# A change to a kernel

A Trainium2 kernel in Tile for eight cores. Each change is traced through the code before it is run; then its result is given, and at the end why.

## The inputs

From the reference program:

~~~python
D_MODEL = 2048
BATCH = 1
SEQ = 256
DEPTH = 2
POOL_WINDOWS = (2, 4, 8, 16)
N_POOL_GROUPS = len(POOL_WINDOWS)
POOL_GROUP_DIM = D_MODEL // N_POOL_GROUPS
HEAD_DIM = 128
N_HEADS = D_MODEL // HEAD_DIM
DILATED_BRANCHES = ((128, 1), (512, 4), (2048, 16))
ATTN_BLOCK = 128
D_FF = 128 * ((8 * D_MODEL // 3 + 127) // 128)
CONV_WIDTH = 3
N_A_LAYERS = DEPTH // 2
N_B_LAYERS = DEPTH - N_A_LAYERS
DEEPNORM_ALPHA = (2.0 * DEPTH) ** 0.25
DEEPNORM_BETA = (8.0 * DEPTH) ** -0.25
LN_EPS = 1e-5
NEG_INF = -1e30
kernel_name = "yoco_pool_dilated_attn_convffn_deepnorm"
_drawn_inputs = setup_float32
def setup_float32(seed: int = 0) -> dict:
    key = jax.random.key(0)
    ks = jax.random.split(key, 20)
    f32 = jnp.float32
    D, G, C, F = D_MODEL, N_POOL_GROUPS, POOL_GROUP_DIM, D_FF
    def nrm(k, shape, scale):
        return jax.random.normal(k, shape, f32) * scale
    return {
        "x": nrm(ks[0], (BATCH, SEQ, D), 1.0),
        "pool_w_in": nrm(ks[1], (N_A_LAYERS, D, D), D ** -0.5),
        "pool_w_grp": nrm(ks[2], (N_A_LAYERS, G, C, C), C ** -0.5),
        "pool_scale": 1.0 + nrm(ks[3], (N_A_LAYERS, D), 0.1),
        "pool_w_out": nrm(ks[4], (N_A_LAYERS, D, D), D ** -0.5 * DEEPNORM_BETA),
        "attn_w_q": nrm(ks[5], (N_B_LAYERS, D, D), D ** -0.5),
        "attn_w_o": nrm(ks[6], (N_B_LAYERS, D, D), D ** -0.5 * DEEPNORM_BETA),
        "shared_w_k": nrm(ks[7], (D, D), D ** -0.5),
        "shared_w_v": nrm(ks[8], (D, D), D ** -0.5 * DEEPNORM_BETA),
        "ffn_w_up": nrm(ks[9], (DEPTH, D, 2 * F), D ** -0.5 * DEEPNORM_BETA),
        "ffn_conv_w": nrm(ks[10], (DEPTH, CONV_WIDTH, 2 * F), CONV_WIDTH ** -0.5),
        "ffn_conv_b": nrm(ks[11], (DEPTH, 2 * F), 0.02),
        "ffn_w_down": nrm(ks[12], (DEPTH, F, D), F ** -0.5 * DEEPNORM_BETA),
        "ln1_g": 1.0 + nrm(ks[13], (DEPTH, D), 0.02),
        "ln1_b": nrm(ks[14], (DEPTH, D), 0.02),
        "ln2_g": 1.0 + nrm(ks[15], (DEPTH, D), 0.02),
        "ln2_b": nrm(ks[16], (DEPTH, D), 0.02),
    }
def setup_float32(seed=0):
    import zlib
    import numpy as np
    out = dict(_drawn_inputs(seed))
    spreads = {}
    factors = {'ffn_conv_b': 8.0}
    for name, (base, spread) in spreads.items():
        noise = np.random.default_rng([zlib.crc32(name.encode()), seed]).standard_normal(out[name].shape)
        drawn = base * np.exp(spread * noise) if base else spread * noise
        out[name] = __import__('jax').numpy.asarray(drawn.astype(out[name].dtype))
    for name, factor in factors.items():
        out[name] = (out[name] * factor).astype(out[name].dtype)
    return out
def setup_inputs():
    return {k: jnp.asarray(v).astype(jnp.bfloat16) for k, v in setup_float32(0).items()}
~~~

## The kernel

This version passes the check below.

~~~python
import numpy as np
import ml_dtypes
from concourse import bass, mybir
from concourse.replica_groups import get_cc_xor_peer_info
BF = mybir.dt.bfloat16
F32 = mybir.dt.float32
I32 = mybir.dt.int32
A = mybir.AluOpType
ACTF = mybir.ActivationFunctionType
ALPHA = float(4.0 ** 0.25)
EPS = 1e-5
FS = 688
NPAIR = 6
GROUPS = [list(range(8))]
def input_shard_spec():
    e8 = ("core_a", "core_b", "hbm")
    g4 = ("core_a", "core_b")
    return {
        "pool_w_in": (None, None, e8),
        "pool_w_grp": (None, g4, None, "hbm"),
        "pool_scale": (None, e8),
        "pool_w_out": (None, e8, None),
        "attn_w_q": (None, None, e8),
        "attn_w_o": (None, e8, None),
        "shared_w_k": (None, e8),
        "shared_w_v": (None, e8),
        "ffn_w_down": (None, e8, None),
    }
def _consts():
    bf = ml_dtypes.bfloat16
    i = np.arange(128)
    ident = np.eye(128)
    sel = (i[:, None] % 16 == np.arange(16)[None, :]).astype(np.float64)
    ones = np.full((128, 128), 1.0 / 2048)
    q, k = i[:, None], i[None, :]
    cd = (q >= k) * (1.0 + ((q - k) % 4 == 0) + ((q - k) % 16 == 0))
    dist = 128 + q - k
    cp = (dist <= 128) * 1.0 + (dist % 4 == 0) + (dist % 16 == 0)
    logc = lambda c: np.where(c > 0, np.log(np.maximum(c, 1.0)), -1e30)
    base = np.concatenate([ident, sel, ones], axis=1).astype(bf)
    masks = np.concatenate([logc(cp), logc(cd)], axis=1).astype(np.float32)
    pools = []
    for w in (2, 4, 8, 16):
        s, t = i[:, None], i[None, :]
        win = (s <= t) & (s > t - w)
        cntA = np.minimum(i + 1, w)
        m0 = win - cntA[None, :] * (s == t)
        m1 = win - w * (s == t)
        mp = ((s - 128) > t - w) * 1.0
        rc = np.stack([1.0 / cntA, np.full(128, 1.0 / w)], axis=1).astype(np.float32)
        pools.append(np.concatenate([m0.astype(bf), np.ascontiguousarray(rc).view(bf), mp.astype(bf), m1.astype(bf)], axis=1))
    place = np.concatenate([np.zeros((128, 112)), sel, np.zeros((128, 112))], axis=1).astype(bf)
    mean = np.ascontiguousarray((i[:, None] % 16 == i[None, :] % 16).astype(np.float32) / 2048).view(bf)
    rows = [(i[:, None] == r0 + 8 * n + i[None, :] // 16).astype(bf) for r0 in (80, 112) for n in range(2)]
    return base, masks, np.stack(pools), np.concatenate([place, mean] + rows, axis=1)
def kernel(tc, ins, outs):
    nc = tc.nc
    base_np, masks_np, pool_np, fin_np = _consts()
    base_d = nc.inline_tensor(base_np, name="cbase")
    pool_d = nc.inline_tensor(pool_np, name="cpool")
    fin_d = nc.inline_tensor(fin_np, name="cfin")
    masks_d = nc.inline_tensor(masks_np, name="cmask")
    x = ins["x"]
    out = outs[0]
    import contextlib
    es = contextlib.ExitStack()
    with es:
        es.enter_context(tc.manual_schedule(engines={
            mybir.EngineType.PE, mybir.EngineType.Activation, mybir.EngineType.DVE,
            mybir.EngineType.Pool, mybir.EngineType.SP}))
        cst = es.enter_context(tc.sbuf_pool(name="cst", bufs=1))
        wts = es.enter_context(tc.sbuf_pool(name="wts", bufs=1))
        wk = es.enter_context(tc.sbuf_pool(name="wk", bufs=2))
        early_cm = tc.sbuf_pool(name="early", bufs=1)
        early = early_cm.__enter__()
        acc = es.enter_context(tc.psum_pool(name="acc", bufs=6))
        lnp = es.enter_context(tc.psum_pool(name="lnp", bufs=2))
        base = cst.tile([128, base_np.shape[1]], BF, name="base")
        ident = base[:, 0:128]
        sel = base[:, 128:144]
        ones = base[:, 144:272]
        masks = cst.tile([128, 256], F32, name="masks")
        poolm0 = cst.tile([128, 132], BF, name="poolm0")
        poolm = cst.tile([128, 256], BF, name="poolm")
        rcb = poolm0[:, 128:132].bitcast(F32)
        dnr = cst.tile([128, 2048], BF, name="dnr")
        actTs = [cst.tile([128, NPAIR, 128], BF, name=f"actT{h}") for h in range(2)]
        warm = cst.tile([128, 2], F32, name="warm")
        xt = [early.tile([128, 2048], BF, name="xt0")] + [early.tile([128, 1024], BF, name=f"xt{h}") for h in (1, 2)]
        xown = [early.tile([16, 2048], BF, name=f"xown{h}") for h in range(2)]
        lnraw = cst.tile([128, 128], BF, name="lnraw")
        scraw = cst.tile([2, 128], BF, name="scraw")
        cvraw = cst.tile([16, FS], BF, name="cvraw")
        w_in = [early.tile([128, 8, 256], BF, name="w_in0")] + [early.tile([128, c, 256], BF, name=f"w_in{i}") for i, c in ((1, 4), (2, 2), (3, 2))]
        jt = early.tile([128, 512], BF, name="jt")
        w_grp = [early.tile([128, 2, 256], BF, name=f"w_grp{i}") for i in range(2)]
        w_out = [early.tile([128, 2, c], BF, name=f"w_out{i}") for i, c in enumerate((512, 512, 512, 512))]
        hist, gates = [], []
        st = {}
        def dep(d, on):
            tc.add_manual_dep(d.ins, on.ins.name, mybir.DependencyInfo(mybir.DependencyClass.Sync, mybir.DependencyReason.DATA), reason="pace")
        def wdma(o, i):
            d = nc.sync.dma_start(out=o, in_=i)
            if len(hist) >= st.get("win", 3):
                dep(d, hist[-st.get("win", 3)])
            for g in gates:
                dep(d, g)
            gates.clear()
            hist.append(d)
        pending = []
        def pump(n=1000):
            for _ in range(min(n, len(pending))):
                pending.pop(0)()
        def MM(*a, **k):
            st["mm"] = nc.tensor.matmul(*a, **k)
        def pace(n=1):
            if pending:
                gate(st["mm"])
                pump(n)
        def gate(ins_):
            gates.append(ins_)
        nc.sync.dma_start(out=xt[0][:], in_=x[0, 0:128, :])
        pid = nc.partition_id(engines=[mybir.EngineType.SP, mybir.EngineType.Activation])
        grp = pid // 2
        pool_r = pool_d[bass.ds(grp, 1), :, :].rearrange("o p f -> (o p) f")
        nc.scalar.dma_start(out=poolm0[:], in_=pool_r[:, 0:132])
        wi_r = ins["pool_w_in"][0].rearrange("(k p) c -> p k c", p=128)
        for t, k0, k1 in zip(w_in, (0, 8, 12, 14), (8, 12, 14, 16)):
            nc.sync.dma_start(out=t[:], in_=wi_r[:, k0:k1, :])
        nc.sync.dma_start(out=base[:], in_=base_d[:, :])
        nc.sync.dma_start(out=scraw[:], in_=ins["pool_scale"][0].rearrange("(k p) -> k p", p=128))
        mine = (pid % 2) * 256
        for i, off in enumerate((mine, 256 - mine)):
            nc.sync.dma_start(out=w_grp[i][:], in_=ins["pool_w_grp"][0, 0, bass.ds(off, 256), :].rearrange("(k p) c -> p k c", p=128))
        wo_r = ins["pool_w_out"][0].rearrange("(k p) c -> p k c", p=128)
        for i in range(2):
            nc.sync.dma_start(out=w_out[i][:], in_=wo_r[:, :, 512 * i:512 * i + 512])
        cwf = ins["ffn_conv_w"].rearrange("l j f -> (l j) f")
        cb = ins["ffn_conv_b"]
        pidg = nc.gpsimd.partition_id()
        def load_small():
            for n, nm in enumerate(("ln1_g", "ln1_b", "ln2_g", "ln2_b")):
                nc.gpsimd.dma_start(out=lnraw[32 * n:32 * n + 32, :], in_=ins[nm].rearrange("l (k p) -> (l k) p", p=128))
        def load_conv():
            for gv in range(2):
                off = pidg * FS + 5504 * gv
                nc.gpsimd.dma_start(out=cvraw[8 * gv:8 * gv + 6, :], in_=cwf[:, bass.ds(off, FS)])
                nc.gpsimd.dma_start(out=cvraw[8 * gv + 6:8 * gv + 8, :], in_=cb[:, bass.ds(off, FS)])
        load_conv()
        def load_rest(after):
            for i in (2, 3):
                d = nc.sync.dma_start(out=w_out[i][:], in_=wo_r[:, :, 512 * i:512 * i + 512])
                dep(d, after)
            nc.sync.dma_start(out=poolm[:], in_=pool_d[bass.ds(pid // 2, 1), :, 132:388].rearrange("o p f -> (o p) f"))
            for i in range(2):
                nc.sync.dma_start(out=xt[1 + i][:], in_=x[0, 128:256, 1024 * i:1024 * i + 1024])
            for h in range(2):
                nc.sync.dma_start(out=xown[h][:], in_=x[0, bass.ds(pid * 16 + 128 * h, 16), :])
        upw = {}
        dnw = {}
        wide = {}
        def queue_up(l, part):
            src = ins["ffn_w_up"][l].rearrange("(k p) f -> p k f", p=128)
            if part == 0:
                wide[l] = wts.tile([128, 16, 752], BF, name=f"upw{l}", tag="upw", bufs=1)
            w = wide[l]
            def load(gv, off, cn, nk, d0):
                kn = 16 // nk
                for kh in range(nk):
                    def go(kh=kh):
                        ks = slice(kn * kh, kn * kh + kn)
                        s = src[:, ks, bass.ds(pid * FS + 5504 * gv + off, cn)]
                        if d0 is not None:
                            wdma(w[:, ks, d0:d0 + cn], s)
                            return
                        t = wts.tile([128, kn, cn], BF, name=f"up{l}_{gv}_{kh}", tag=f"up_{gv}_{kh}")
                        wdma(t[:], s)
                        for k in range(kn):
                            upw[l, gv, kn * kh + k] = t[:, k, :]
                    pending.append(go)
            if part == 0:
                load(0, 0, 320, 2, 0)
                load(1, 0, 256, 4, None)
            else:
                load(1, 256, 432, 4, 320)
                load(0, 304, 384, 4, None)
        def up_lhs(l, i, gv, k):
            w = wide[l]
            if i == 5:
                return w[:, k, 256:368]
            j = i if i < 2 else i - 2
            if (i < 2) == (gv == 0):
                c = 128 * j if gv == 0 else 368 + 128 * j
                return w[:, k, c:c + 128]
            return upw[l, gv, k][:, 128 * j:128 * j + 128]
        def queue_dn(l):
            src = ins["ffn_w_down"][l]
            def main(c):
                t = wts.tile([128, 5, 512], BF, name=f"dn{l}_{c}", tag=f"dn{c}")
                cs = slice(c * 512, c * 512 + 512)
                wdma(t[:, 0:2, :], src[0:256, cs].rearrange("(k p) c -> p k c", p=128))
                wdma(t[:, 2:5, :], src[304:688, cs].rearrange("(k p) c -> p k c", p=128))
                dnw[l, c] = t
            def rem():
                wdma(dnr[0:48, :], src[256:304, :])
                dnw[l, 4] = dnr
            pending.extend([lambda: main(0), rem, lambda: main(1), lambda: main(2), lambda: main(3)])
        queue_up(0, 0)
        queue_up(0, 1)
        queue_dn(0)
        lnv = cst.tile([128, 128], F32, name="lnv")
        scv = cst.tile([128, 2], F32, name="scv")
        cvv = cst.tile([128, 5, 16], F32, name="cvv")
        cvr = cst.tile([112, 8], F32, name="cvr")
        def prep_params1():
            ps2 = lnp.tile([128, 2], BF, name="ps_prm2", tag="ln")
            nc.tensor.transpose(ps2[:], scraw[:], ident[0:2, 0:2])
            nc.vector.tensor_copy(scv[:], ps2[:])
        def prep_params2():
            ps = lnp.tile([128, 128], BF, name="ps_prm", tag="ln")
            nc.tensor.transpose(ps[:], lnraw[:], ident)
            nc.vector.tensor_copy(lnv[:], ps[:])
        def prep_params3():
            ps3 = lnp.tile([128, 7, 16], BF, name="ps_prm3", tag="ln")
            for i, (c0, n) in enumerate(((0, 128), (128, 128), (304, 128), (432, 128), (560, 128), (256, 64), (192, 112))):
                nc.tensor.transpose(ps3[0:n, i, :], cvraw[:, c0:c0 + n], ident[0:16, 0:16])
            nc.vector.tensor_copy(cvv[:], ps3[:, 0:5, :])
            nc.vector.tensor_copy(cvr[0:64, :], ps3[0:64, 5, 0:8])
            nc.vector.tensor_copy(cvr[64:112, :], ps3[64:112, 6, 8:16])
        def cw(l, gv, j, i):
            c = 3 * l + j
            return cvr[:, c:c + 1] if i == 5 else cvv[:, i, 8 * gv + c:8 * gv + c + 1]
        def cbias(l, gv, i):
            c = 6 + l
            if i == 5:
                return cvr[0:48, c:c + 1] if gv == 0 else cvr[64:112, c:c + 1]
            return cvv[:, i, 8 * gv + c:8 * gv + c + 1]
        resid = {}
        def prep_resid(h):
            ps = lnp.tile([128, 256], F32, name="ps_res", tag="ln")
            for k in range(16):
                MM(ps[:, 16 * k:16 * k + 16], xown[h][:, 128 * k:128 * k + 128], ident[0:16, 0:16], start=True, stop=True)
            r = wk.tile([128, 256], BF, name=f"res{h}", tag=f"res{h}", bufs=1)
            nc.scalar.copy(r[:], ps[:])
            resid[h] = r
        def evac(o, i, n):
            return nc.vector.tensor_copy(o, i) if n % 2 else nc.scalar.copy(o, i)
        side = []
        convs = []
        def flush():
            while convs:
                convs.pop(0)()
        mults, silus = [], []
        def silu():
            while silus:
                silus.pop(0)()
        def mult():
            while mults:
                mults.pop(0)()
        def drip(n=1):
            if st.get("hold"):
                return
            for _ in range(min(n, len(side))):
                side.pop(0)()
        def open_round(items):
            aps, n, rx = [], 0, []
            for kind, h in items:
                if kind == "px":
                    ts = [wk.tile([128, 2, 128], BF, name=f"peer{h}", tag="peer")]
                elif kind == "ag":
                    ts = [wk.tile([128, 8, 128], BF, name=f"hT{h}_{i}", tag=f"hT{h}_{i}") for i in range(2)]
                elif kind == "rs":
                    ts = [wk.tile([128, c], BF, name=f"recv{h}_{i}", tag=f"recv{h}_{i}", bufs=2 - h) for i, (_, c) in enumerate(PIECE)]
                else:
                    ts = [wk.tile([128, 512], BF, name=f"og{h}_{i}", tag=f"og{h}_{i}", bufs=1) for i in range(4)]
                rx.append(((kind, h), ts, n))
                n += len(ts)
                aps += [t[:] for t in ts]
            cm = tc.collective(replica_groups=GROUPS, shared_outs=aps, sems=n)
            cc = cm.__enter__()
            for key, ts, i in rx:
                st.setdefault(("rx", key), []).append((ts, cc.sems[i:i + len(ts)]))
            st["cm"], st["cc"] = cm, cc
        def close_round():
            st["cm"].__exit__(None, None, None)
        rounds = [[("rs", 0), ("ag", 0), ("rs", 1), ("ag", 1), ("rs", 0)],
                  [("ag", 0), ("rs", 1), ("ag", 1), ("rs", 0)],
                  [("out", 0), ("rs", 1), ("out", 1)]]
        def next_round():
            close_round()
            open_round(rounds.pop(0))
        PIECE = ((0, 1024), (1024, 768), (1792, 256))
        WIN = [(0, k) for k in range(8)] + [(1, k) for k in range(4)] + [(2, 0), (2, 1), (3, 0), (3, 1)]
        def p_xg(h):
            xg = early.tile([128, 16, 128], BF, name=f"xg{h}")
            for k4 in range(4):
                ps = acc.tile([128, 4, 128], F32, name="ps_xg", tag="acc")
                for kk in range(4):
                    k = 4 * k4 + kk
                    sl = slice(128 * k, 128 * k + 128)
                    if h == 0:
                        MM(ps[:, kk, :], xt[0][:, sl], poolm0[:, 0:128], start=True, stop=True)
                    else:
                        MM(ps[:, kk, :], xt[1 + k // 8][:, 128 * (k % 8):128 * (k % 8) + 128], poolm[:, 128:256], start=True, stop=False)
                        MM(ps[:, kk, 0:16], xt[0][:, sl], poolm[:, 0:16], start=False, stop=True)
                evac(xg[:, 4 * k4:4 * k4 + 4, :], ps[:], k4)
            st["xg", h] = xg
        def p_1(h, k0, k1):
            xg = st["xg", h]
            if k0 == 0:
                st["p1", h] = [acc.tile([128, 128], F32, name="ps_p1", tag="acc") for _ in range(2)]
            pss = st["p1", h]
            for k in range(k0, k1):
                for c in range(2):
                    MM(pss[c][:], w_in[WIN[k][0]][:, WIN[k][1], 128 * c:128 * c + 128], xg[:, k, :], start=(k == 0), stop=(k == 15))
            if k1 < 16:
                return
            if h == 0:
                load_rest(st["mm"])
            pT = wk.tile([128, 2, 128], BF, name=f"pT{h}", tag="pT")
            nc.scalar.copy(pT[:, 0, :], pss[0][:])
            st["pTev"] = evac(pT[:, 1, :], pss[1][:], 1 - h)
            cc = st["cc"]
            (peer,), (sem,) = st["rx", ("px", h)].pop(0)
            for arm in tc.SwitchCoreId([mybir.EngineType.Pool]):
                to = get_cc_xor_peer_info(arm.logical, 1, node_id_4=arm.node_id_4)
                cc.remote_dma(peer[:], pT[:], remote_sem=sem, pid=to.peer_pid, routing_id=to.peer_routing_id, dma_engine_mask=to.peer_dma_mask)
                cc.wait_inc(sem, to.peer_dma_mask.bit_count(), acquire=[peer[:]])
            st["pT", h] = (pT, peer)
        def junks(n):
            for _ in range(n):
                junk = acc.tile([128, 512], F32, name="ps_j", tag="acc")
                MM(junk[:], ident, w_in[0][:, 0:2, :].rearrange("p a b -> p (a b)"), start=True, stop=True)
        def p_2(h):
            mT = wk.tile([128, 2, 128], BF, name=f"mT{h}", tag="mT")
            ps = [acc.tile([128, 128], F32, name="ps_p2", tag="acc") for _ in range(2)]
            for i in range(2):
                if i == 1:
                    junks(4 if h == 0 else 1)
                for e in range(2):
                    for c in range(2):
                        MM(ps[e][:], w_grp[i][:, c, 128 * e:128 * e + 128], st["pT", h][i][:, c, :], start=(i + c == 0), stop=(i + c == 2))
            nc.scalar.mul(mT[:, 0, :], ps[0][:], scv[:, 0:1])
            if h == 0:
                nc.vector.tensor_scalar(mT[:, 1, :], ps[1][:], scv[:, 1:2], None, A.mult)
            else:
                nc.scalar.mul(mT[:, 1, :], ps[1][:], scv[:, 1:2])
            st["mT", h] = mT
        def new_part(h):
            st["part", h] = [wk.tile([128, c], BF, name=f"part{h}_{i}", tag=f"part{h}_{i}", bufs=1) for i, (_, c) in enumerate(PIECE)]
        def part_out(h, n, ps, sc=None):
            c0, cn, eng = {0: (0, 512, 0), 1: (512, 512, 0 if st.get("dve_busy") else 1), 2: (1024, 512, 0), 3: (1536, 256, 1), 4: (1792, 256, 0)}[n]
            pc = (0, 0, 1, 1, 2)[n]
            o = st["part", h][pc][:, c0 - PIECE[pc][0]:c0 - PIECE[pc][0] + cn]
            if sc is None:
                ev = evac(o, ps, eng)
            elif eng:
                ev = nc.vector.tensor_scalar(o, ps, sc, None, A.mult)
            else:
                ev = nc.scalar.mul(o, ps, sc)
            st["ev", n] = ev
            if n == 4:
                rs_send(h)
        def cols(n):
            return ((n, 512 * n, 512),) if n < 3 else ((3, 1536, 256), (4, 1792, 256))
        def p_3(h, n):
            if n == 0:
                new_part(h)
            mT = st["mT", h]
            for m, c0, cn in cols(n):
                ps = acc.tile([128, cn], F32, name="ps_p3", tag="acc")
                for e in range(2):
                    MM(ps[:], mT[:, e, :], w_out[n][:, e, c0 - 512 * n:c0 - 512 * n + cn], start=(e == 0), stop=(e == 1))
                part_out(h, m, ps[:], rcb[:, h:h + 1])
        def rs_send(h):
            part = st["part", h]
            cc = st["cc"]
            recv, sems = st["rx", ("rs", h)].pop(0)
            for i in range(len(PIECE)):
                cc.remote_dma_broadcast_einops(recv[i][:], part[i][:], remote_sem=sems[i], rearrange="R (S t) d -> S (R t) d", sizes={"t": 16})
            for i in range(len(PIECE)):
                cc.wait_inc(sems[i], 16, acquire=[recv[i][:]])
            st["recv", h] = recv
            if h == 0:
                st["rs0"] = st.get("rs0", 0) + 1
                if st["rs0"] > 2:
                    next_round()
        def x_sel(h, act=True, folds=(8, 4)):
            recv = st["recv", h]
            y = wk.tile([128, 256], F32, name=f"y{h}", tag=f"y{h}", bufs=1)
            yy = wk.tile([128, 16, 2, 16], BF, name=f"yy{h}", tag=f"yy{h}", bufs=1)
            for k0, kn in (((0, 16),) if act else ((0, 8), (8, 8))):
                ps = lnp.tile([128, 16 * kn], F32, name="ps_y", tag="ln")
                for k in range(k0, k0 + kn):
                    q, c0 = next((i, c) for i, (c, n) in enumerate(PIECE) if c <= 128 * k < c + n)
                    MM(ps[:, 16 * (k - k0):16 * (k - k0) + 16], recv[q][:, 128 * k - c0:128 * k - c0 + 128], sel, start=True, stop=True)
                kl = slice(k0, k0 + kn)
                sl = slice(16 * k0, 16 * (k0 + kn))
                nc.vector.scalar_tensor_tensor(y[:, sl], resid[h][:, sl], ALPHA, ps[:], A.mult, A.add)
                yv = y[:, sl].rearrange("p (k t) -> p k t", t=16)
                nc.scalar.activation(yy[:, kl, 1, :], yv, ACTF.Square)
                if act:
                    nc.scalar.copy(yy[:, kl, 0, :], yv)
                else:
                    nc.vector.tensor_copy(yy[:, kl, 0, :], yv)
            st["y", h], st["yy", h] = y, yy
            if act:
                v = yy
                for n in folds:
                    r = wk.tile([128, n, 2, 16], BF if n == folds[-1] else F32, name=f"fold{h}{n}", tag=f"fold{h}{n}", bufs=1)
                    nc.gpsimd.tensor_tensor(r[:], v[:, 0:n, :, :], v[:, n:2 * n, :, :], A.add)
                    v = r
                st["yy", h] = v
        def x_stat(h, lnidx, l, last=False, now=False, rsq=""):
            y, yy = st["y", h], st["yy", h]
            yv = y[:].rearrange("p (k t) -> p k t", t=16)
            sp = lnp.tile([128, 32], F32, name="ps_st", tag="ln")
            nk = yy.shape[1]
            for k in range(nk):
                MM(sp[:], ones, yy[:, k, :, :].rearrange("p a t -> p (a t)"), start=(k == 0), stop=(k == nk - 1))
            sm = wk.tile([128, 6, 16], F32, name=f"sm{h}", tag=f"sm{h}", bufs=1)
            mu, ve, rs, t0, t1 = (sm[:, i, :] for i in range(5))
            bc = lambda v: v.unsqueeze(1).to_broadcast([128, 16, 16])
            gcol = 64 * lnidx + 16 * l
            g_b = lnv[:, gcol:gcol + 16].unsqueeze(2).to_broadcast([128, 16, 16])
            b_b = lnv[:, gcol + 32:gcol + 48].unsqueeze(2).to_broadcast([128, 16, 16])
            V = nc.vector
            hb = wk.tile([128, 256], BF, name=f"hb{h}", tag=f"hb{h}")
            hbv = hb[:].rearrange("p (k t) -> p k t", t=16)
            def half(q):
                kl = slice(8 * q, 8 * q + 8)
                st["hbi"] = V.tensor_tensor(hbv[:, kl, :], yv[:, kl, :], b_b[:, kl, :], A.add)
                if last:
                    st["hb", h] = hb
                    return
                cc = st["cc"]
                hT, sems = st["rx", ("ag", h)].pop(0) if q == 1 else st["rx", ("ag", h)][0]
                cc.remote_dma_broadcast_einops(hT[q][:], hb[:, 128 * q:128 * q + 128], remote_sem=sems[q], repeat="R p f -> S p R f")
                if q == 1:
                    for i in range(2):
                        cc.wait_inc(sems[i], 16, acquire=[hT[i][:]])
                    st["hT", h] = hT
                    resid[h] = hb
                    if h == 1 and len(rounds) == 3:
                        next_round()
            def scaled(q):
                kl = slice(8 * q, 8 * q + 8)
                V.tensor_tensor(yv[:, kl, :], yv[:, kl, :], rs.unsqueeze(1).to_broadcast([128, 8, 16]), A.mult)
            head = [
                lambda: V.tensor_copy(mu, sp[:, 0:16]),
                lambda: V.scalar_tensor_tensor(t0, mu, -1.0, mu, A.mult, A.mult),
                lambda: V.scalar_tensor_tensor(ve, sp[:, 16:32], EPS, t0, A.add, A.add)]
            sub = lambda: (nc.gpsimd if rsq == '' else V).tensor_tensor(yv, yv, bc(mu), A.subtract)
            mg = lambda: V.tensor_tensor(yv, yv, g_b, A.mult)
            if rsq == "sqrt":
                side.extend(head + [
                    lambda: nc.scalar.activation(t0, ve, ACTF.Sqrt),
                    sub,
                    lambda: V.reciprocal(rs, t0),
                    mg])
            elif rsq == "ln":
                side.extend(head + [
                    lambda: [nc.scalar.activation(t0, ve, ACTF.Ln), nc.scalar.activation(rs, t0, ACTF.Exp, scale=-0.5), sub()],
                    mg])
            else:
                side.extend(head + [
                    lambda: V.tensor_scalar(rs.bitcast(I32), ve.bitcast(I32), -0.5, float(0x5F3759DF), A.mult, A.add),
                    lambda: V.scalar_tensor_tensor(t0, rs, -0.5, rs, A.mult, A.mult),
                    sub,
                    lambda: V.tensor_tensor(t1, t0, ve, A.mult),
                    lambda: V.scalar_tensor_tensor(rs, t1, 1.5, rs, A.add, A.mult),
                    mg,
                    lambda: V.scalar_tensor_tensor(t0, rs, -0.5, rs, A.mult, A.mult),
                    lambda: V.tensor_tensor(t1, t0, ve, A.mult),
                    lambda: V.scalar_tensor_tensor(rs, t1, 1.5, rs, A.add, A.mult)])
            side.extend([lambda: scaled(0), lambda: scaled(1), lambda: half(0), lambda: half(1)])
            drip(99 if now else 4)
        def x_out(h):
            hb = st["hb", h]
            obs = [wk.tile([128, 128], BF, name=f"ob{n}", tag=f"ob{n}") for n in range(2)]
            ogs, sems = st["rx", ("out", h)].pop(0)
            for n in range(2):
                ps = acc.tile([128, 128], BF, name="ps_out", tag="acc")
                nc.tensor.transpose(ps[:], hb[:, 128 * n:128 * n + 128], ident)
                evac(obs[n][:], ps[:], n)
            cc = st["cc"]
            for n in range(4):
                cc.remote_dma_broadcast_einops(ogs[n][:], obs[n // 2][64 * (n % 2):64 * (n % 2) + 64, :], remote_sem=sems[n], repeat="R (k t) d -> S (R t) (k d)", sizes={"t": 16})
            for n in range(4):
                cc.wait_inc(sems[n], 16, acquire=[ogs[n][:]])
            st["og", h] = ogs
        def prep_final():
            ps = lnp.tile([128, 2, 128], BF, name="ps_rt", tag="ln")
            for n in range(2):
                nc.tensor.transpose(ps[:, n, :], resid[1][:, 128 * n:128 * n + 128], ident)
            r = wk.tile([128, 2, 128], BF, name="rtok", tag="rtok", bufs=1)
            nc.vector.tensor_copy(r[:], ps[:])
            pg = acc.tile([128, 4, 128], F32, name="ps_gb", tag="acc")
            for i in range(4):
                MM(pg[:, i, :], finc[:, 496 + 128 * i:624 + 128 * i], lnraw[:], start=True, stop=True)
            nc.scalar.copy(gb[:].rearrange("p a n d -> p (a n) d"), pg[:])
            st["rtok"] = r
        def x_final():
            recv = st["recv", 1]
            V = nc.vector
            y = wk.tile([128, 2, 128], F32, name="yf", tag="yf", bufs=1)
            z = wk.tile([128, 2, 128], F32, name="zf", tag="zf", bufs=1)
            ob = wk.tile([128, 2, 128], BF, name="obf", tag="obf", bufs=1)
            sums = wk.tile([128, 2, 2], F32, name="sums", tag="sums", bufs=1)
            sm = wk.tile([128, 6], F32, name="smf", tag="smf", bufs=1)
            sp = acc.tile([128, 2], F32, name="ps_st", tag="acc")
            for n in range(2):
                ps = lnp.tile([128, 128], F32, name="ps_y", tag="ln")
                for k in range(8):
                    q, c0 = next((i, c) for i, (c, w) in enumerate(PIECE) if c <= 128 * (8 * n + k) < c + w)
                    o = 128 * (8 * n + k) - c0
                    MM(ps[:], place[:, 112 - 16 * k:240 - 16 * k], recv[q][:, o:o + 128], start=(k == 0), stop=(k == 7))
                V.scalar_tensor_tensor(y[:, n, :], st["rtok"][:, n, :], ALPHA, ps[:], A.mult, A.add, accum_out=sums[:, n, 0:1])
                nc.scalar.activation(z[:, n, :], y[:, n, :], ACTF.Square, accum_out=sums[:, n, 1:2])
            for n in range(2):
                MM(sp[:], mean, sums[:, n, :], start=(n == 0), stop=(n == 1))
            V.tensor_copy(sm[:, 0:2], sp[:])
            V.scalar_tensor_tensor(sm[:, 2:3], sm[:, 0:1], sm[:, 0:1], sm[:, 1:2], A.mult, A.subtract)
            nc.scalar.activation(sm[:, 3:4], sm[:, 2:3], ACTF.Sqrt, scale=-1.0, bias=epst[:])
            def zz(n):
                V.scalar_tensor_tensor(z[:, n, :], y[:, n, :], sm[:, 0:1], gb[:, 0, n, :], A.subtract, A.mult)
            def oo(n):
                V.scalar_tensor_tensor(ob[:, n, :], z[:, n, :], sm[:, 4:5], gb[:, 1, n, :], A.mult, A.add)
            zz(0)
            V.reciprocal(sm[:, 4:5], sm[:, 3:4])
            oo(0)
            zz(1)
            oo(1)
            ogs, sems = st["rx", ("out", 1)].pop(0)
            cc = st["cc"]
            for n in range(4):
                cc.remote_dma_broadcast_einops(ogs[n][:], ob[64 * (n % 2):64 * (n % 2) + 64, n // 2, :], remote_sem=sems[n], repeat="R (k t) d -> S (R t) (k d)", sizes={"t": 16})
            for n in range(4):
                cc.wait_inc(sems[n], 16, acquire=[ogs[n][:]])
            close_round()
            st["og", 1] = ogs
        def x_store(h, after=None):
            for n in range(4):
                d = nc.sync.dma_start(out=out[0, 128 * h:128 * h + 128, 512 * n:512 * n + 512], in_=st["og", h][n][:])
                if after is not None:
                    dep(d, after)
        def hk(h, k):
            return st["hT", h][k // 8][:, :, 16 * (k % 8):16 * (k % 8) + 16]
        ubs = []
        def up_units(l, h, stream=False):
            units = []
            pss = {}
            actT = actTs[h]
            st["act", h] = actT
            ub = ubs[h]
            order = [(i, gv) for gv in range(2) for i in range(2)] + [(i, gv) for i in range(2, 5) for gv in (1, 0)] + [(5, 0)]
            def unit(i, gv, kr=range(16)):
                n, ng = (128, 2) if i < 5 else (112, 1)
                gs = range(ng)
                if i not in pss:
                    pss[i] = acc.tile([n, ng, 128], F32, name="ps_u", tag="acc")
                    if h == 1:
                        nc.vector.tensor_copy(ub[0:n, i, 0:ng, 0:2], ubs[0][0:n, i, 0:ng, 128:130])
                ps = pss[i]
                for k in kr:
                    MM(ps[:, gv, :], up_lhs(l, i, gv, k), hk(h, k), start=(k == 0), stop=(k == 15))
                if kr[-1] != 15:
                    return
                if i < 5 and gv == (0 if i < 2 else 1):
                    drip(2)
                    return
                convs.append(lambda: conv(i, n, gs))
            def conv(i, n, gs):
                ps, ng = pss[i], len(gs)
                tail_ = i == 5
                nc.scalar.copy(ub[0:n, i, 0:ng, 2:130], ps[:])
                cv = wk.tile([128, 2, 128], F32, name="cv", tag="cv", bufs=3)
                for g in gs:
                    if g == 1:
                        nc.scalar.activation(cv[0:n, g, :], ps[:, g, :], ACTF.Identity, bias=cbias(l, 1, i), scale=cw(l, g, 2, i))
                    else:
                        nc.scalar.mul(cv[0:n, g, :], ps[:, g, :], cw(l, g, 2, i))
                silu()
                for j in (1, 0):
                    for g in gs:
                        nc.vector.scalar_tensor_tensor(cv[0:n, g, :], ub[0:n, i, g, j:128 + j], cw(l, g, j, i), cv[0:n, g, :], A.mult, A.add)
                        if j == 1:
                            mult()
                        drip(1)
                sg = wk.tile([128, 128], F32, name="sg", tag="sg", bufs=3)
                gp, vp, vg = (slice(0, 48), slice(64, 112), 0) if i == 5 else (slice(0, 128), slice(0, 128), 1)
                def dosilu():
                    nc.scalar.activation(sg[vp, :], cv[gp, 0, :], ACTF.Silu, bias=cbias(l, 0, i))
                    mults.append(lambda: nc.vector.scalar_tensor_tensor(actT[gp, i, :], cv[vp, vg, :], cbias(l, 1, i), sg[vp, :], A.add, A.mult) if i == 5 else nc.gpsimd.tensor_tensor(actT[gp, i, :], cv[vp, vg, :], sg[vp, :], A.mult))
                silus.append(dosilu)
                if tail_ and not stream:
                    silu()
                    drip(st.get("tail_drip", 2))
                    mult()
            if stream:
                units = [lambda i=i, gv=gv: unit(i, gv) for i, gv in order[:4]]
                for gv in (1, 0):
                    for kq in range(4):
                        units.append(lambda gv=gv, kq=kq: [unit(i, gv if i < 5 else 0, range(4 * kq, 4 * kq + 4)) for i in (range(2, 5) if gv == 0 else (5, 2, 3, 4))])
                units[-1] = lambda f=units[-1]: [f(), flush(), silu(), mult()]
                return units
            return [lambda i=i, gv=gv: unit(i, gv) for i, gv in order]
        def down_units(l, h, late=False):
            pss = {}
            def main(n):
                if n == 0:
                    new_part(h)
                pss[n] = acc.tile([128, 512], F32, name="ps_d", tag="acc")
                for k in range(3 if n == 0 else 4):
                    MM(pss[n][:], st["act", h][:, k, :], dnw[l, n][:, k, :], start=(k == 0), stop=False)
            def rem(n):
                for k in ((3, 4) if n == 0 else (4,)):
                    MM(pss[n][:], st["act", h][:, k, :], dnw[l, n][:, k, :], start=False, stop=False)
                MM(pss[n][:], st["act", h][:, 5, :], dnw[l, 4][:, 512 * n:512 * n + 512], start=False, stop=True)
                part_out(h, n, pss[n][:])
            def fmain(m):
                _, c0, cn = cols(3)[m]
                pss[3 + m] = acc.tile([128, cn], F32, name="ps_d", tag="acc")
                for k in range(4):
                    MM(pss[3 + m][:], st["act", h][:, k, :], dnw[l, 3][:, k, c0 - 1536:c0 - 1536 + cn], start=(k == 0), stop=False)
            def frem(m):
                _, c0, cn = cols(3)[m]
                MM(pss[3 + m][:], st["act", h][:, 4, :], dnw[l, 3][:, 4, c0 - 1536:c0 - 1536 + cn], start=False, stop=False)
                MM(pss[3 + m][:], st["act", h][:, 5, :], dnw[l, 4][:, c0:c0 + cn], start=False, stop=True)
                part_out(h, 3 + m, pss[3 + m][:])
            def full(m):
                fmain(m)
                frem(m)
            U = lambda f, n: (lambda: f(n))
            mains = [U(main, 0), U(main, 1), U(main, 2)]
            rems = [U(rem, 0), U(rem, 1), U(rem, 2)]
            def k4s():
                for n in range(5):
                    ks = (3, 4) if n == 0 else (4,)
                    for k in ks:
                        if n < 3:
                            MM(pss[n][:], st["act", h][:, k, :], dnw[l, n][:, k, :], start=False, stop=False)
                        else:
                            _, c0, cn = cols(3)[n - 3]
                            MM(pss[n][:], st["act", h][:, k, :], dnw[l, 3][:, k, c0 - 1536:c0 - 1536 + cn], start=False, stop=False)
            def k5(n):
                _, c0, cn = cols(n)[0] if n < 3 else cols(3)[n - 3]
                MM(pss[n][:], st["act", h][:, 5, :], dnw[l, 4][:, c0:c0 + cn], start=False, stop=True)
                part_out(h, n, pss[n][:])
            if late:
                return mains + [U(fmain, 0), U(fmain, 1), k4s] + [U(k5, n) for n in range(5)]
            return mains + rems + [U(full, 0), U(full, 1)]
        kT = [None, None]
        vv = [None, None]
        def attn_units(h):
            nk = 128 * (h + 1)
            m0 = 0 if h else 128
            L = {}
            def proj(key, w, hd):
                ps = acc.tile([128, 128], F32, name="ps_" + key, tag="acc")
                for k in range(16):
                    MM(ps[:], w[:, k, 128 * hd:128 * hd + 128], hk(h, k), start=(k == 0), stop=(k == 15))
                return ps
            def q(hd):
                ps = proj("q", wq, hd)
                qT = wk.tile([128, 128], BF, name="qT", tag="qT")
                nc.scalar.mul(qT[:], ps[:], float(128 ** -0.5))
                L["q", hd] = qT
            def kk(hd):
                ps = proj("k", wkk, hd)
                if h == 0:
                    kT[hd] = cst.tile([128, 256], BF, name=f"kT{hd}")
                nc.scalar.copy(kT[hd][:, 128 * h:128 * h + 128], ps[:])
            def v(hd, half):
                if half == 0:
                    L["psv"] = acc.tile([128, 128], F32, name="ps_v", tag="acc")
                ps = L["psv"]
                rng = ((0, 9), (9, 16)) if h and hd else ((0, 8), (8, 16))
                for k in range(*rng[half]):
                    MM(ps[:], wv[:, k, 128 * hd:128 * hd + 128], hk(h, k), start=(k == 0), stop=(k == 15))
                if half == len(rng) - 1:
                    L["vT", hd] = wk.tile([128, 128], BF, name="vT", tag="vT")
                    nc.scalar.copy(L["vT", hd][:], ps[:])
            def vt(hd):
                pv = acc.tile([128, 128], BF, name="ps_vt", tag="acc")
                nc.tensor.transpose(pv[:], L["vT", hd][:], ident)
                if hd == 0:
                    vv[h] = cst.tile([128, 256], BF, name=f"v{h}")
                nc.scalar.copy(vv[h][:, 128 * hd:128 * hd + 128], pv[:])
            def sa(hd):
                ps = acc.tile([128, nk], F32, name="ps_s", tag="acc")
                MM(ps[:], L["q", hd][:], kT[hd][:, 0:nk], start=True, stop=True)
                sb = wk.tile([128, 256], F32, name="s", tag="s")
                nc.vector.tensor_tensor(sb[:, 0:nk], ps[:], masks[:, m0:256], A.add)
                sm = wk.tile([128, 4], F32, name="asm", tag="asm")
                nc.vector.tensor_reduce(sm[:, 0:1], sb[:, 0:nk], mybir.AxisListType.X, A.max, negate=True)
                L["s", hd] = (sb, sm)
            def sx(hd):
                sb, sm = L["s", hd]
                nc.scalar.activation(sb[:, 0:nk], sb[:, 0:nk], ACTF.Exp, bias=sm[:, 0:1], accum_out=sm[:, 1:2])
            def sb_(hd):
                sb, sm = L["s", hd]
                nc.vector.reciprocal(sm[:, 2:3], sm[:, 1:2])
                drip(1)
                pb = wk.tile([128, 256], BF, name="pb", tag="pb")
                nc.vector.tensor_scalar(pb[:, 0:nk], sb[:, 0:nk], sm[:, 2:3], None, A.mult)
                L["pb", hd] = pb
            def pt(hd):
                pp = acc.tile([128, 2, 128], BF, name="ps_pt", tag="acc")
                for b in range(h + 1):
                    nc.tensor.transpose(pp[:, b, :], L["pb", hd][:, 128 * b:128 * b + 128], ident)
                pT = wk.tile([128, 2, 128], BF, name="pTT", tag="pTT")
                nc.scalar.copy(pT[:, 0:h + 1, :], pp[:, 0:h + 1, :])
                L["pT", hd] = pT
            def pv_(hd):
                L["oT", hd] = wk.tile([128, 128], BF, name="oT", tag="oT")
                po = acc.tile([128, 128], F32, name="ps_o", tag="acc")
                for b in range(h + 1):
                    MM(po[:], vv[b][:, 128 * hd:128 * hd + 128], L["pT", hd][:, b, :], start=(b == 0), stop=(b == h))
                nc.scalar.copy(L["oT", hd][:], po[:])
            def o(hd, n):
                if hd == 0 and n == 0:
                    new_part(h)
                if hd == 0:
                    L["wo", n] = acc.tile([128, 512], F32, name="ps_wo", tag="acc")
                MM(L["wo", n][:], L["oT", hd][:], wo[:, hd, 512 * n:512 * n + 512], start=(hd == 0), stop=(hd == 1))
                if hd == 1:
                    part_out(h, n, L["wo", n][:])
            def o3():
                for m, c0, cn in cols(3):
                    ps = acc.tile([128, cn], F32, name="ps_wo", tag="acc")
                    for hd in range(2):
                        MM(ps[:], L["oT", hd][:], wo[:, hd, c0:c0 + cn], start=(hd == 0), stop=(hd == 1))
                    part_out(h, m, ps[:])
            F = lambda f, *a: (lambda: f(*a))
            N = lambda: None
            U = [("q0", q, 0), ("k0", kk, 0), ("y", N), ("sa0", sa, 0), ("q1", q, 1), ("sx0", sx, 0), ("st", N), ("k1", kk, 1)]
            if h == 0:
                U += [("sb0", sb_, 0), ("v0a", v, 0, 0), ("sa1", sa, 1), ("d", drip, 4), ("v0b", v, 0, 1), ("sx1", sx, 1), ("v1a", v, 1, 0), ("vt0", vt, 0), ("pt0", pt, 0), ("d", drip, 99), ("sb1", sb_, 1),
                      ("v1b", v, 1, 1), ("pv0", pv_, 0), ("pt1", pt, 1), ("vt1", vt, 1), ("o00", o, 0, 0), ("o01", o, 0, 1), ("pv1", pv_, 1), ("o02", o, 0, 2),
                      ("o10", o, 1, 0), ("o11", o, 1, 1), ("o12", o, 1, 2), ("o3", o3)]
            else:
                U[-1:] = [("sb0", sb_, 0), ("d", drip, 99), ("v0a", v, 0, 0), ("v0b", v, 0, 1), ("k1", kk, 1), ("vt0", vt, 0), ("pt0", pt, 0), ("v1a", v, 1, 0), ("sa1", sa, 1),
                          ("pv0", pv_, 0), ("v1b", v, 1, 1), ("sx1", sx, 1), ("sb1", sb_, 1), ("o00", o, 0, 0), ("o01", o, 0, 1), ("vt1", vt, 1), ("o02", o, 0, 2)]
                st["tail"] = {0: [F(pt, 1)], 1: [F(pv_, 1)], 2: [F(o, 1, 0), F(o, 1, 1), F(o, 1, 2), F(o3)]}
            return [(u[0], F(u[1], *u[2:])) for u in U]
        def run(units, bg=(), late_flush=()):
            bgd = {}
            for i, f in bg:
                bgd.setdefault(i, []).append(f)
            for i, u in enumerate(units):
                if isinstance(u, tuple):
                    i, u = u
                u()
                for f in bgd.get(i, ()):
                    f()
                if i not in late_flush:
                    flush()
        def table(fn):
            nc.scalar.activation(warm[:, 1:2], warm[:, 0:1], fn)
        open_round([("px", 0), ("rs", 0), ("px", 1), ("ag", 0), ("rs", 1), ("ag", 1)])
        nc.vector.memset(warm[:], 1.0)
        nc.gpsimd.memset(dnr[:], 0.0)
        for h in range(2):
            nc.gpsimd.memset(actTs[h][:, 5, :], 0.0)
        table(ACTF.Sqrt)
        nc.vector.memset(jt[:], 1.0)
        for _ in range(8):
            junk = acc.tile([128, 512], F32, name="ps_j", tag="acc")
            MM(junk[:], jt[:, 0:128], jt[:], start=True, stop=True)
        p_xg(0)
        p_1(0, 0, 16)
        load_small()
        prep_params1()
        p_2(0)
        for n in range(4):
            p_3(0, n)
        gate(st["ev", 3])
        pump(2)
        p_xg(1)
        prep_resid(0)
        prep_params2()
        p_1(1, 0, 4)
        x_sel(0, False)
        p_1(1, 4, 12)
        gate(st["mm"])
        pump(1)
        x_stat(0, 0, 0, rsq="sqrt")
        p_1(1, 12, 16)
        gate(st["pTev"])
        pump(1)
        drip(99)
        gate(st["hbi"])
        pump(2)
        prep_resid(1)
        prep_params3()
        p_2(1)
        for n in range(4):
            p_3(1, n)
        gate(st["mm"])
        pump(5)
        early_cm.__exit__(None, None, None)
        late = es.enter_context(tc.sbuf_pool(name="late", bufs=1, reuse_waits="tile"))
        wq = late.tile([128, 16, 256], BF, name="wq")
        wkk = late.tile([128, 16, 256], BF, name="wkk")
        wv = late.tile([128, 16, 256], BF, name="wv")
        wo = late.tile([128, 2, 2048], BF, name="wo")
        for h in range(2):
            ub = late.tile([128, NPAIR, 2, 130], F32, name=f"ub{h}")
            ubs.append(ub)
        nc.vector.memset(ubs[0][:, :, :, 0:2], 0.0)
        finc = late.tile([128, 1008], BF, name="finc")
        place, mean = finc[:, 0:240], finc[:, 240:496].bitcast(F32)
        gb = late.tile([128, 2, 2, 128], BF, name="gb")
        epst = late.tile([128, 1], F32, name="epst")
        nc.vector.memset(epst[:], EPS)
        for t, src in ((wq, ins["attn_w_q"][0]), (wkk, ins["shared_w_k"]), (wv, ins["shared_w_v"]), (wo, ins["attn_w_o"][0])):
            r = src.rearrange("(k p) c -> p k c", p=128)
            nk_ = r.shape[1] // 2
            for i in range(2):
                if t is wo and i == 0:
                    pending.append(lambda: nc.sync.dma_start(out=masks[:], in_=masks_d[:, :]))
                pending.append(lambda t=t, r=r, i=i, nk_=nk_: wdma(t[:, nk_ * i:nk_ * i + nk_, :], r[:, nk_ * i:nk_ * i + nk_, :]))
        def hold(v):
            st["hold"] = v
        def paced(*idx):
            return [(i, pace) for i in idx]
        ua = up_units(0, 0, True)
        ub1 = up_units(0, 1)
        run(ua[:9], [(2, lambda: x_sel(1, False)), (3, lambda: x_stat(1, 0, 0, now=True, rsq="sqrt")), (3, lambda: table(ACTF.Silu)), (3, lambda: [gate(st["hbi"]), pump(9)])], (2,))
        run(ub1[:2] + ua[9:11] + ub1[2:3] + ua[11:])
        run(ub1[3:7], paced(0))
        run(down_units(0, 0), paced(7))
        st["tail_drip"] = 99
        run(ub1[7:], paced(0, 1, 2, 3, 3) + [(1, lambda: x_sel(0, False)), (2, lambda: [silu(), mult()]), (2, lambda: x_stat(0, 1, 0))], (0,))
        drip(99)
        st["tail_drip"] = 2
        queue_up(1, 0)
        queue_up(1, 1)
        nc.scalar.preload_act_table_set("natural_log_exp_and_others")
        st["dve_busy"] = True
        run(down_units(0, 1, True))
        st["dve_busy"] = False
        queue_dn(1)
        pending.append(lambda: wdma(finc[:], fin_d[:, :]))
        run(attn_units(0), paced("q0", "q0", "k0", "q1", "v1b") + [("y", lambda: x_sel(1, False)), ("st", lambda: x_stat(1, 1, 0, rsq="ln"))])
        run(attn_units(1), paced("q0", "q0", "q0", "q0", "q1", "k1", "v1a", "v1b", "pv0", "o00") + [("y", lambda: x_sel(0, False)), ("st", lambda: x_stat(0, 0, 1, rsq="ln"))])
        tail = [(i, f) for i, fs in st["tail"].items() for f in fs]
        run(up_units(1, 0), tail + [(3, lambda: table(ACTF.Silu))] + paced(3, 4, 5, 6, 7) + [(5, lambda: x_sel(1, True, (8,))), (8, lambda: x_stat(1, 0, 1)), (10, lambda: hold(True))], (5,))
        hold(False)
        drip(99)
        pump()
        st["dve_busy"] = True
        run(down_units(1, 0))
        st["dve_busy"] = False
        run(up_units(1, 1), [(2, lambda: x_sel(0)), (5, lambda: x_stat(0, 1, 1, True)), (8, lambda: hold(True))], (2,))
        hold(False)
        drip(99)
        run(down_units(1, 1), [(0, lambda: x_out(0)), (0, lambda: table(ACTF.Sqrt))])
        x_store(0, st["mm"])
        prep_final()
        x_final()
        x_store(1)
~~~

## The check

Each version is built for the chip and then run in the instruction-level simulator with its race detector on. The run must end, and the outputs must be finite and agree with the reference within bounds. A version can fail by a data race, a semaphore race, a deadlock, NaN or inf, wrong values, a read of memory that it has not written, or a refusal by the build. The simulator fills memory that was never written with NaN and refuses most reads of bytes that still belong to an earlier tile. Tile gives a tile its slot at its first write; tiles of one tag take their slots in the order in which the code first writes them, while other ready work may be reordered; a deadlock over slots is found when the kernel is built. The race detector takes semaphore waits and drains, with what follows from them, as order. Queue order serves between TensorE's matmuls and transposes, except in the row-tile case below; on another engine it does not order a compute instruction's write after an earlier compute instruction's read, whatever the distance. It also counts as data races, when nothing orders them, two engines on one PSUM bank and 32-partition quadrant, reads included; two matmuls from different row tiles of one tiling mode into one bank and quadrant; and two Pool instructions in which different Q7 cores both read or both write the same 16 partitions, the cores being counted from each operand's start partition. A wait on an engine's compute instruction covers its earlier compute instructions. Most reads of SBUF or PSUM bytes last written under another tensor's name are refused, padding included.

## Change 1, to the kernel above

~~~diff
--- before.py
+++ after.py
@@ -516,18 +516,20 @@
                     o = 128 * (8 * n + k) - c0
                     MM(ps[:], place[:, 112 - 16 * k:240 - 16 * k], recv[q][:, o:o + 128], start=(k == 0), stop=(k == 7))
                 V.scalar_tensor_tensor(y[:, n, :], st["rtok"][:, n, :], ALPHA, ps[:], A.mult, A.add, accum_out=sums[:, n, 0:1])
-                nc.scalar.activation(z[:, n, :], y[:, n, :], ACTF.Square, accum_out=sums[:, n, 1:2])
+                if n == 0:
+                    nc.scalar.activation(z[:, n, :], y[:, n, :], ACTF.Square, accum_out=sums[:, n, 1:2])
+                else:
+                    V.scalar_tensor_tensor(z[:, n, :], y[:, n, :], 1.0, y[:, n, :], A.mult, A.mult, accum_out=sums[:, n, 1:2])
             for n in range(2):
                 MM(sp[:], mean, sums[:, n, :], start=(n == 0), stop=(n == 1))
-            V.tensor_copy(sm[:, 0:2], sp[:])
-            V.scalar_tensor_tensor(sm[:, 2:3], sm[:, 0:1], sm[:, 0:1], sm[:, 1:2], A.mult, A.subtract)
-            nc.scalar.activation(sm[:, 3:4], sm[:, 2:3], ACTF.Sqrt, scale=-1.0, bias=epst[:])
+            V.scalar_tensor_tensor(sm[:, 2:3], sp[:, 0:1], sp[:, 0:1], sp[:, 1:2], A.mult, A.subtract)
+            V.tensor_scalar(sm[:, 3:4], sm[:, 2:3], -1.0, EPS, A.mult, A.add)
+            nc.gpsimd.tensor_scalar(sm[:, 4:5], sm[:, 3:4], -0.5, None, A.pow)
             def zz(n):
-                V.scalar_tensor_tensor(z[:, n, :], y[:, n, :], sm[:, 0:1], gb[:, 0, n, :], A.subtract, A.mult)
+                V.scalar_tensor_tensor(z[:, n, :], y[:, n, :], sp[:, 0:1], gb[:, 0, n, :], A.subtract, A.mult)
             def oo(n):
                 V.scalar_tensor_tensor(ob[:, n, :], z[:, n, :], sm[:, 4:5], gb[:, 1, n, :], A.mult, A.add)
             zz(0)
-            V.reciprocal(sm[:, 4:5], sm[:, 3:4])
             oo(0)
             zz(1)
             oo(1)
@@ -856,7 +858,7 @@
         run(up_units(1, 1), [(2, lambda: x_sel(0)), (5, lambda: x_stat(0, 1, 1, True)), (8, lambda: hold(True))], (2,))
         hold(False)
         drip(99)
-        run(down_units(1, 1), [(0, lambda: x_out(0)), (0, lambda: table(ACTF.Sqrt))])
+        run(down_units(1, 1), [(0, lambda: x_out(0))])
         x_store(0, st["mm"])
         prep_final()
         x_final()
~~~

### Trace

1. The hunks in order.
 - `x_final`, Square: for n=1 it moves from ScalarE to a VectorE `scalar_tensor_tensor` on `y[:, 1, :]`, writing `z[:, 1, :]` and `sums[:, 1, 1:2]`.
 - `V.tensor_copy(sm[:, 0:2], sp[:])` goes. The variance step now takes `sp[:, 0:1]`, `sp[:, 0:1]` and `sp[:, 1:2]`, where `sp` is a PSUM tile (tag "acc", one bank).
 - The `Sqrt` activation with `epst` and the later reciprocal become a VectorE `tensor_scalar` into `sm[:, 3:4]` and a Pool `tensor_scalar` with `A.pow` into `sm[:, 4:5]`.
 - `zz` takes its mean from `sp[:, 0:1]` instead of `sm[:, 0:1]`.
 - `table(ACTF.Sqrt)` leaves the background list of `down_units(1, 1)`.

2. Square for n=1. The operands are `y[:, n, :]` twice, immediate 1.0, out `z[:, n, :]`, `accum_out=sums[:, n, 1:2]`. The result is (y·1)·y, summed over 128 columns, the same quantity that the activation accumulated. Both inputs are fp32 in SBUF and start at partition 0, so the quadrant rule for two SBUF inputs is met. Is `y[:, 1, :]` written first? The preceding `V.scalar_tensor_tensor(y[:, n, :], ...)` writes it on the same engine, and Tile tracks this RAW dependence and supplies the wait. `sums` entries: n=0 gives columns 0 (VectorE) and 1 (ScalarE); n=1 gives both from VectorE. All four are written before `MM(sp[:], mean, sums[:, n, :], ...)`. This closes.

3. The `sp` accumulation. Trip n=0 has start=True, trip n=1 stop=True, out [128, 2] fp32. Column 0 is the mean of y, column 1 the mean of y². The `mean` constant has 1/2048 where i%16 agrees, so each partition holds its token's value. No VectorE write touches `sp`. This part is unchanged.

4. The variance line: `V.scalar_tensor_tensor(sm[:, 2:3], sp[:, 0:1], sp[:, 0:1], sp[:, 1:2], A.mult, A.subtract)`. Argument order, taken from `V.scalar_tensor_tensor(y[:, n, :], st["rtok"][:, n, :], ALPHA, ps[:], A.mult, A.add, ...)`, is out, first tensor, scalar, second tensor. So the first tensor is `sp[:, 0:1]`, the pointer scalar is `sp[:, 0:1]` and the second tensor is `sp[:, 1:2]`. How many PSUM tensor inputs is that? The scalar does not count, but the first and second tensors are both tensor inputs, and both lie in PSUM. The Trainium skill's PSUM page states that a VectorE instruction may take at most one tensor input from PSUM, and that with two the second is read as zeros and no error is reported. The removed `tensor_copy` had been the line that put both into SBUF.

5. Do other lines of the kernel do this? `x_sel` uses `resid` (SBUF) with `ps[:]`; `sa` adds `ps[:]` to `masks` (SBUF); `x_stat` uses `mu` and `sp[:, 16:32]` with `t0`, one PSUM tensor. `x_final`'s y line has `rtok` and `ps`, one. The changed line is the only one with two. No printed line makes it lawful.

6. What follows if it is executed as the chip does? `sm[:, 2:3]` becomes mu² − 0. The next line gives −mu² + EPS, where the correct value is var + EPS. With EPS = 1e-5, a token whose |mu| exceeds about 0.00316 gets a negative base, and a power of −0.5 is NaN. A token below that gets a huge positive scale, at least about 316 instead of one near 1 over the deviation. Either way the output is ruined, so a run that follows the chip does not come out right. A build that applies the operand rule refuses the line before any run.

7. `V.tensor_scalar(sm[:, 3:4], sm[:, 2:3], -1.0, EPS, A.mult, A.add)` computes −(mu² − E[y²]) + EPS, correct algebra given a correct input. Operands are fp32 SBUF. `epst` is still set by memset and simply no longer read; this is harmless.

8. `nc.gpsimd.tensor_scalar(sm[:, 4:5], sm[:, 3:4], -0.5, None, A.pow)`. Both operands are SBUF, so the ban on PSUM for GpSimd is kept. Each Q7 core reads and writes only its own 16 partitions, since both operands start at partition 0. The Trainium skill does not say whether GpSimd has pow. The read of `sm[:, 3:4]` follows a VectorE write and `oo(0)` reads `sm[:, 4:5]` after it; Tile puts the cross-engine waits. In the Pool queue this instruction stands after the waits of `rs_send(1)` and of `x_out(0)`. Could that form a cycle? The former wait must already be met for `recv` to be read. The latter depends on sends issued earlier by every core, none of which depends on `x_final`. No cycle appears.

9. `zz`: `V.scalar_tensor_tensor(z[:, n, :], y[:, n, :], sp[:, 0:1], gb[:, 0, n, :], ...)`. Tensors `y` and `gb` are SBUF and `sp[:, 0:1]` is a pointer scalar, which does not count toward the PSUM limit. Does `sp` stay alive? It is the last "acc" tile written; the `ps_out`, `ps_gb` and `ps_d` tiles precede it, so no later tile wants the slot. Only VectorE reads the bank after the last matmul, so no bank conflict arises. `z[:, 0, :]` was written by ScalarE Square and is overwritten by `zz(0)` after the dependence through `sp`. This closes.

10. Removed reciprocal and table. `sm[:, 4:5]` is now written by Pool instead. `oo(0)` still comes after `zz(0)`; for n=1 `oo(1)` reads the same `sm[:, 4:5]`. The removed `table(ACTF.Sqrt)` only warmed a table. The remaining ScalarE functions are Square for n=0 and copies; the Trainium skill says a compiler pass loads the table each activation needs. No semaphore hangs on that line.

11. Weighing. Races, slots, the Pool queue and table loads all close. One fault stands, on every schedule: the variance line with two PSUM tensor inputs. The earliest place to meet it is an operand check at build. If the build let it through and the simulator copied the chip's zeros, NaN from the negative base would follow. A tool that ignored the limit would compute the right value, which leaves some chance of a pass. The forecast is a refusal of that instruction at build.

Verdict before the run: the build refuses it (chance of passing: 27 in 100).

### Result

The version was refused by the build.

~~~text
AssertionError: tensor_scalar on nc.gpsimd: op0=pow and op1=bypass must each be one of bypass, add, subtract, mult, max, min, is_equal, is_gt, is_ge, is_le, is_lt, the Pool engine's TENSOR_SCALAR op set (neuron-cc: NCC_IXCG966 "Instruction engine check failed (Pool)"; a bit-vector op pair is a Vector-engine-only form there, NCC_IBIR766). not_equal and the bit-vector ops run on nc.vector.tensor_scalar; divide, pow, mod and abs_max on neither engine's tensor_scalar
~~~

## Trying a fix

The message rejects `nc.gpsimd.tensor_scalar(sm[:, 4:5], sm[:, 3:4], -0.5, None, A.pow)`: op0=pow is outside the Pool op set, and pow runs on neither engine's `tensor_scalar`, so moving the line to VectorE cures nothing. The change added it to replace the `Sqrt` activation and reciprocal. A repair must put (var + EPS) to the power -0.5 into `sm[:, 4:5]`. The seed and two Newton rounds of `x_stat` do that with mult and add, and keep ScalarE's `Sqrt` out of the tail. Behind it stands the variance line that step 4 names, with `sp[:, 0:1]` and `sp[:, 1:2]` both as PSUM tensor inputs. A `tensor_scalar` with one tensor and two pointer scalars computes the same difference without restoring the copy.

~~~diff
--- before.py
+++ after.py
@@ -523,7 +523,11 @@
             for n in range(2):
                 MM(sp[:], mean, sums[:, n, :], start=(n == 0), stop=(n == 1))
-            V.scalar_tensor_tensor(sm[:, 2:3], sp[:, 0:1], sp[:, 0:1], sp[:, 1:2], A.mult, A.subtract)
+            V.tensor_scalar(sm[:, 2:3], sp[:, 0:1], sp[:, 0:1], sp[:, 1:2], A.mult, A.subtract)
             V.tensor_scalar(sm[:, 3:4], sm[:, 2:3], -1.0, EPS, A.mult, A.add)
-            nc.gpsimd.tensor_scalar(sm[:, 4:5], sm[:, 3:4], -0.5, None, A.pow)
+            V.tensor_scalar(sm[:, 4:5].bitcast(I32), sm[:, 3:4].bitcast(I32), -0.5, float(0x5F3759DF), A.mult, A.add)
+            for _ in range(2):
+                V.scalar_tensor_tensor(sm[:, 2:3], sm[:, 4:5], -0.5, sm[:, 4:5], A.mult, A.mult)
+                V.tensor_tensor(sm[:, 5:6], sm[:, 2:3], sm[:, 3:4], A.mult)
+                V.scalar_tensor_tensor(sm[:, 4:5], sm[:, 5:6], 1.5, sm[:, 4:5], A.add, A.mult)
             def zz(n):
                 V.scalar_tensor_tensor(z[:, n, :], y[:, n, :], sp[:, 0:1], gb[:, 0, n, :], A.subtract, A.mult)
~~~

No pow remains, and each Newton form already passes in `x_stat`. Column 2 of `sm` is free once column 3 is computed, and column 5 was unused, so the six columns suffice. The variance line now has one PSUM tensor and two fp32 pointer scalars, and only VectorE reads that bank. The new risk is the build's view of two pointer scalars in PSUM, a form that no passing line shows. Two Newton rounds should be accurate enough for a bf16 result. Chance of passing: 86 in 100.

The patched version passed the check.

The message shows that the pow line stopped the build, and the run shows that the Newton chain and the two PSUM pointer scalars pass the check; the patched version was not run on a chip. The variance hunk was not tried alone, so it is not proven that its old form fails the check. The patch cures the fault. It gives up the change's Pool step: seven VectorE instructions do that work. The code shows no other place to mend.

## Why change 1 failed

The deciding rule comes from the message: the Pool engine's `tensor_scalar` has a fixed op set, and an op outside it is refused at the call, whatever the data, order or schedule. Before the change, a ScalarE `Sqrt` activation and `V.reciprocal` formed the inverse deviation, so no op outside the set was asked for.

The second fault rests on the PSUM page's rule that step 4 cites, not on a message. The removed `tensor_copy` into SBUF had kept the variance line clear of it, and pointer scalars do not count toward that limit.

On a chip. The build refuses this version, so no program exists and nothing reaches a chip.

The trace in hindsight. The verdict, that the build refuses the version, was right, but it was reached by a wrong cause. "The forecast is a refusal of that instruction at build" in step 11 is false: it means the variance line with two PSUM tensor inputs, while the message names the pow line.

Step 8 met the deciding line, left open whether GpSimd has pow and moved on; the message settles it as not allowed in `tensor_scalar`.

Step 8 is also false in "stands after the waits of `rs_send(1)` and of `x_out(0)`": `cc.wait_inc` by default executes nothing and holds no engine.

Step 11 is false in "One fault stands": the pow line is another, and it is the one met.

The fault of step 4 is sound by the PSUM page. That earlier call did not stop the build before the pow call did, and no run shows how later build checks or the simulator treat it. The patched version does not have it: in its variance line `sp[:, 0:1]` is the one PSUM tensor input.

To carry over. When a change moves an arithmetic step to another engine's `tensor_scalar`, check each op against that engine's op set before weighing operands or order; pow is on neither the Pool nor the Vector `tensor_scalar`.
